# A change to a kernel

A Trainium2 kernel in raw Bass. Each change is traced through the code before it is run; then its result is given, and at the end why.

## The inputs

From the reference program:

~~~python
D_MODEL = 1024
BATCH = 1
SEQ = 256
DEPTH = 1
CHUNK = 64
D_MIX = D_MODEL
D_LRU = D_MIX // 2
D_SGU = D_MIX - D_LRU
LRU_HEADS = 8
LRU_HEAD_DIM = D_LRU // LRU_HEADS
CONV_WIDTH = 4
LRU_C = 8.0
SGU_HEADS = 8
SGU_HEAD_DIM = D_SGU // SGU_HEADS
SGU_BLOCK = 128
N_GROUPS = 4
EXPERTS_PER_GROUP = 8
N_EXPERTS = N_GROUPS * EXPERTS_PER_GROUP
TOP_K = 2
D_EXPERT = D_MODEL // 2
MOE_BLOCK = 512
EPS = 1e-6
DEPTH_2 = 2
HEAD_DIM = 64
A_HEADS = 8
B_HEADS = 4
C_HEADS = 4
A_WIDTH = A_HEADS * HEAD_DIM
B_WIDTH = B_HEADS * HEAD_DIM
C_WIDTH = C_HEADS * HEAD_DIM
MIX_WIDTH = A_WIDTH + B_WIDTH + C_WIDTH
MOBA_BLOCK = 256
MOBA_TOPK = 3
MOBA_QCHUNK = 128
RET_CHUNK = 256
MLSTM_CHUNK = 128
PAD_MULT = 256
CONV_K = 4
RMS_EPS = 1e-6
HEAD_NORM_EPS = 1e-5
ROPE_BASE = 10000.0
SPLIT_SIZES = [A_WIDTH] * 4 + [B_WIDTH] * 4 + [C_WIDTH] * 5 + [C_HEADS, C_HEADS]
N_IN = sum(SPLIT_SIZES)
_drawn_inputs = setup_inputs
def setup_inputs(seed=0):
    out = dict(first_inputs(seed))
    for name, value in second_inputs(seed + 1).items():
        if name != "x":
            out[name + "_2"] = value
    return out
def setup_inputs(seed=0):
    import zlib
    import numpy as np
    out = dict(_drawn_inputs(seed))
    spreads = {}
    factors = {'norm1_g': 2.972,
     'conv_b': 2.888,
     'gate_a_b': 44.829,
     'gate_i_b': 32.68,
     'sgu_ln_g': 14.647,
     'sgu_ln_b': 7.894,
     'sgu_b': 8.0,
     'norm2_g': 3.75,
     'router_group_b': 8.0,
     'router_expert_b': 23.737,
     'final_g': 10.508,
     'conv_b_2': 6.296,
     'ret_norm_w_2': 110.163,
     'mlstm_norm_w_2': 100.754,
     'final_norm_w_2': 24.297}
    for name, (base, spread) in spreads.items():
        noise = np.random.default_rng([zlib.crc32(name.encode()), seed]).standard_normal(out[name].shape)
        drawn = base * np.exp(spread * noise) if base else spread * noise
        out[name] = __import__('jax').numpy.asarray(drawn.astype(out[name].dtype))
    for name, factor in factors.items():
        out[name] = (out[name] * factor).astype(out[name].dtype)
    return out
~~~

## The kernel

This version passes the check below. Parts that the changes do not touch are left out, as marked.

~~~python
from contextlib import ExitStack
import numpy as np
import concourse.bass as bass
from concourse import mybir
F32 = mybir.dt.float32
F32R = mybir.dt.float32r
ALU = mybir.AluOpType
ACT = mybir.ActivationFunctionType
AX = mybir.AxisListType.X
T = 256
NS = 8
CAP = 64
# ... lines 13 to 33 left out
U_CQK, U_ROWS, U_RV, U_MV, U_CO, U_BR, U_AQ, U_AK, U_AV, U_AQ1, U_AK1, U_AV1, U_CG, U_BG, U_AG, U_OUT, NU = (
    0, 2, 3, 4, 5, 6, 8, 9, 10, 11, 12, 13, 14, 15, 16, 18, 22)
BY_TOKEN = (U_RV, U_MV, U_AV, U_AV1)
PIECES = [(l, u, i) for l in range(2) for u, i in
          [(u, i) for i in range(0 if l else 1, 4) for u in (0, 1)] + [(U_ROWS, 0)]
          + [(u, i) for u in range(3, U_OUT) for i in range(2)] + [(u, i) for v in (18, 20) for i in range(2) for u in (v, v + 1)]]
POOLED = tuple(n for n, (l, u, i) in enumerate(PIECES) if i == 1 and u in (4, 7, 10, 13))
def build(nc, p, out):
    pe, act, dve, pool, sp = nc.tensor, nc.scalar, nc.vector, nc.gpsimd, nc.sync
    with ExitStack() as ctx:
# ... lines 44 to 69 left out
        sb("both", NCONST - EARLY + 768 + 512 + 256 + 1024 + 2048 + 1152)
        (ring,) = overlay(ring=(NS - 2, 4096))
        raw0, hi0, raw1, hi1, raw2, hi2, raw3, hi3, HH, HL, YH, YL = overlay(
            raw0=(2048,), hi0=(2048,), raw1=(2048,), hi1=(2048,), raw2=(2048,), hi2=(2048,), raw3=(2048,), hi3=(2048,),
            HH=(8, T), HL=(8, T), YH=(8, T), YL=(8, T))
# ... lines 75 to 111 left out
        def ahead(U):
            return U % NU in (4, 5)
        def unit_place(U):
            if ahead(U):
                return (early0, early1)[U % NU - 4][:, :]
            return raw[U % 4][:, 0:1024 if U % NU == U_ROWS else 2048]
        def unit_source(U):
            return p["units"][U // NU, U % NU][:, 0:1024 if U % NU == U_ROWS else 2048]
        def unit_signal(U):
            return s_ahead[U % NU - 4] if ahead(U) else s_ring[U % 4]
        def unit_arrival(U):
            if ahead(U):
                return unit_signal(U), 16 * (U // NU + 1)
            return unit_signal(U), 16 * (len(turns_of[U % 4]) + sum(not ahead(x) for x in range(U % 4, U + 1, 4)))
# ... lines 126 to 142 left out
        s_hi, s_lo, s_lop, s_hh, s_hl, s_unit, s_sqx, s_sqy, s_st2, s_rt2, s_rs, s_rcT, s_xs = (
# ... lines 144 to 199 left out
        def first_sp():
            sp.dma_start(cols[:, :], p["cols"]).then_inc(s_cols, 16)
            sp.dma_start(cst[:, 0:FEW], p["cst"][:, 0:FEW]).then_inc(s_cst, 16)
            sp.dma_start(xT[:, :, :], p["x"]).then_inc(s_x, 16)
            for n in range(FIRST):
                if n == W_IN[0]:
                    sp.dma_start(place(n)[:, 0:4, :], stream[n][:, 0:4, :]).then_inc(s_ring[slot_of[n]], 16)
                else:
                    sp.dma_start(place(n), stream[n]).then_inc(s_ring[slot_of[n]], 16)
                if n == ADA[3]:
                    sp.dma_start(place(W_IN[0])[:, 4:8, :], stream[W_IN[0]][:, 4:8, :]).then_inc(s_more[slot_of[W_IN[0]]], 16)
            sp.dma_start(cst[:, FEW:EARLY], p["cst"][:, FEW:EARLY]).then_inc(s_b1, 16)
            sp.dma_start(scr[:, 0:3072], p["b1"]).then_inc(s_b1, 16)
            sp.dma_start(rows[:, :], p["rows"]).then_inc(s_b1, 16)
            sp.dma_start(rw[:, :, :], p["rw"]).then_inc(s_b1, 16)
        def slot_free(n, half=1):
            held = [m for m in turns_of[slot_of[n]] if m < n]
            if held:
                sp.wait_ge(*freed(held[-1], half))
            elif slot_of[n] == 7:
                sp.wait_ge(s_proj, 19)
        def stream_sp(first, last):
            for n in range(first, last):
                slot_free(n)
                sp.dma_start(place(n), stream[n]).then_inc(s_ring[slot_of[n]], 16)
        def experts_sp(first, last):
            for n in range(first, last):
                for m in range(first_load(n), first_load(n) + 6, 2):
                    if m in HALVED:
                        for half in range(2):
                            for x in (m, m + 1):
                                slot_free(x, half)
                                h = slice(4 * half, 4 * half + 4)
                                sp.dma_start(place(x)[:, h, :], stream[x][:, h, :]).then_inc((s_more if half else s_ring)[slot_of[x]], 16)
# ... lines 234 to 291 left out
        def mixer_pe():
# ... lines 293 to 454 left out
            both = oh.rearrange("p i n -> p (i n)")
            pe.matmul(bank[2][:, 128:192], con("low"), both, start=True, stop=False)
            pe.matmul(bank[2][:, 160:192], con("one", 0, 128), oh[:, 0, :], start=False, stop=True).then_inc(s_tok, 1)
            pe.matmul(bank[3][:, 256:320], con("one", 0, 128), both, start=True, stop=True).then_inc(s_tok, 1)
# ... lines 459 to 983 left out
        def overflow(length, again):
# ... lines 985 to 991 left out
            def one(ex):
# ... lines 993 to 1010 left out
                for i, name in enumerate(("expert_w1", "expert_w3")):
                    for half in range(2):
                        n = 2 * i + half
                        if n:
                            sp.wait_ge(r["by_pe"], 3 + n)
                        sp.dma_start(v3(wb, 4), p[name][bass.ds(ex, 1)].rearrange(
# ... lines 1017 to 1033 left out
                for half in range(2):
                    if half:
                        sp.wait_ge(r["by_pe"], 9)
                    else:
                        sp.wait_ge(r["by_pe"], 7)
                    sp.dma_start(v3(wb, 4), p["expert_w2"][bass.ds(ex, 1)].rearrange(
# ... lines 1040 to 1074 left out
        def second_block():
# ... lines 1076 to 1079 left out
            av, bcv = (v3(scr[:, 6672 + 1024 * i:7696 + 1024 * i], 2) for i in range(2))
            br, bt, tmp4 = (v3(scr[:, 8720 + 1024 * i:9744 + 1024 * i], 4) for i in range(3))
            squares = v3(scr[:, 3600:5648], 8)
            root, first, mean, rcol = (small[:, a:a + 2] for a in (314, 316, 318, 312))
            spread = v3(rt[:, :], 2)
            X1f, X2f = flat(X1[:, :, :]), flat(X2[:, :, :])
            ri, rf, ra, re = X2f[0:4, 0:T], X2f[0:4, T:2 * T], X2f[0:4, 2 * T:3 * T], X1f[0:4, 0:T]
            rw_, rv = rows[0:4, 384:640], rows[0:4, 640:896]
            rB, rg, rM = [X3[0:4, i, :] for i in range(3)]
            yb, em = br[:, 0:2, :], v3(rows[:, 384:896], 2)
            yc, den = cp[:, 0:2, 0:T], cp[:, 2:4, 0:T]
            nsq, nrt = (co, tmp4[:, 0:2, :]), (v3(X2f[:, 0:512], 2), tmp4[:, 2:4, :])
            hs = flat(hT[:, :, :])
            XA = [hs[:, 384 * i:384 * i + 384] for i in range(4)]
            XB = [hs[:, 1536:1920], rows[:, 0:384]]
            z8 = small[:, 64:128].rearrange("p (h n) -> p h n", h=8)
            RCOL, RS = (5, 10), (7, 12)
            def gc(l, i, n=1):
                return small[:, 240 + 8 * l + i:240 + 8 * l + i + n]
            def take(chain, n):
                for _ in range(n):
                    next(chain, None)
            def rows_of(u, i):
                if u == U_ROWS:
                    return 0, 8
                if u < 2:
                    return 2 * i, 2
                return (4 - 4 * i, 4) if u >= U_OUT else (4 * i, 4)
            def split_of(n):
                l, u, i = PIECES[n]
                U = NU * l + u
                k, c = rows_of(u, i)
                w = 128 if u == U_ROWS else T
                return U, [v3(x[:, 0:8 * w], 8)[:, k:k + c, :] for x in (unit_place(U), hi4[U % 4], lo4[U % 4])]
            def whole(l, u, k):
                return l == 0 and u < 2 and k < 2
            def made(l, u, k):
                if whole(l, u, k):
                    return unit_arrival(u)
                for n, (m, v, i) in enumerate(PIECES):
                    at, c = rows_of(v, i)
                    if (m, v) == (l, u) and at <= k < at + c:
                        pooled = sum(x in POOLED for x in range(n))
                        return (s_lop, pooled + 1) if n in POOLED else (s_lo, n - pooled + 1)
            def pieces_up_to(l, u, i):
                l, u = (l, u) if u < NU else (l + 1, u - NU)
                return max([n + 1 for n, (m, v, x) in enumerate(PIECES) if m < l or (m, v) == (l, u) and x <= i], default=0)
            def unit_bank(l, u):
                if u < 3 and l:
                    return bank[u]
                return bank[{0: 3, 1: 4, 2: 5, 3: 0, 4: 1}[u] if u < 5 and not l else 3 + u % 3]
            taken = {"high": 0, "low": 0, "pool": 0}
            def high(l, u, i=3):
                for N in range(taken["high"], pieces_up_to(l, u, i)):
                    U, (src, hi, _) = split_of(N)
                    act.wait_ge(*unit_arrival(U))
                    if ahead(U):
                        act.wait_ge(s_unit, U - 3)
                    act.activation(part(hi), src, ACT.Copy).then_inc(s_hi, 1)
                    taken["high"] = N + 1
            def low_half(e, N, signal):
                _, (src, hi, lo) = split_of(N)
                e.wait_ge(s_hi, N + 1)
                e.tensor_tensor(part(lo), src, hi, ALU.subtract).then_inc(signal, 1)
            def low(l, u, i=3):
                for N in range(taken["low"], pieces_up_to(l, u, i)):
                    if N not in POOLED:
                        low_half(dve, N, s_lo)
                    taken["low"] = N + 1
            def pool_low(l, u, i=3):
                for N in range(taken["pool"], pieces_up_to(l, u, i)):
                    if N in POOLED:
                        low_half(pool, N, s_lop)
                    taken["pool"] = N + 1
            def before_scale(l, k):
                return col("nw2", 8 + k) if l else gw[:, k:k + 1]
            def high_of(l, k):
                return act.activation(part(HH[:, k, :]), xT[:, k, :], ACT.Copy, scale=before_scale(l, k))
            def whole_of(k):
                return act.activation(yT[:, k, :], xT[:, k, :], ACT.Copy, scale=gw[:, k:k + 1])
            def low_of(l, k):
                return dve.scalar_tensor_tensor(part(HL[:, k, :]), xT[:, k, :], before_scale(l, k), HH[:, k, :], ALU.mult, ALU.subtract)
            def x_high(l, k):
                high_of(l, k).then_inc(s_hh, 1)
            def x_low(l, k):
                dve.wait_ge(s_hh, 8 * l + k + 1 if l else (k - 2) % 8 + 1)
                low_of(l, k).then_inc(s_hl, 1)
            def root_table():
                act.activation(trow[:, 0:1], E6, ACT.Sqrt)
            def residual_act():
                root_table()
                act.wait_ge(s_gw, 1)
                act.wait_ge(s_down, 2 * NP)
                high(0, 1, 1)
                act.wait_ge(s_add, 2)
                for k in range(2):
                    whole_of(k).then_inc(s_fin, 1)
                for k in range(2, 8, 2):
                    act.wait_ge(s_add, k + 2)
                    x_high(0, k)
                    x_high(0, k + 1)
                    if k < 6:
                        high(0, 1, k // 2 + 1)
                x_high(0, 0)
                x_high(0, 1)
            def residual_dve():
                add_dve(0)
                for k in range(2, 8, 2):
                    add_dve(k // 2)
                    low(0, 1, k // 2)
                    x_low(0, k)
                    x_low(0, k + 1)
                x_low(0, 0)
                x_low(0, 1)
            def again(signal):
                for k in range(8):
                    t = high_of(0, k)
                for k in range(2):
                    t = whole_of(k)
                t.then_inc(signal, 1)
                dve.wait_ge(signal, 1)
                for k in range(8):
                    low_of(0, k)
            def second_sp():
                for U in range(6, 2 * NU):
                    sp.wait_ge(s_unit, NU if ahead(U) else U - 3)
                    sp.dma_start(unit_place(U), unit_source(U)).then_inc(unit_signal(U), 16)
                for i in range(4):
                    sp.wait_ge(s_od, i + 1)
                    sp.dma_start(out[:, 2 * i:2 * i + 2, :], yT[:, 2 * i:2 * i + 2, :]).then_inc(s_out, 16)
                sp.wait_ge(s_out, 64)
            def second_pe():
                def start(l, u):
                    free = {8: (s_gm, 4 * l + 1), 9: (s_br, 2 * l + 1), 10: (s_br, 2 * l + 2),
                            11: (s_aq, 2 * l + 1), 12: (s_ak, 2 * l + 1), 13: (s_av, 4 * l + 2), 14: (s_aq, 2 * l + 2),
                            15: (s_ak, 2 * l + 2), 16: (s_av, 4 * l + 4), 17: (s_cg, l + 1), 18: (s_gm, 4 * l + 2),
                            19: (s_gm, 4 * l + 3), 20: (s_gm, 4 * l + 4), 21: (s_xo, 4 * l + 1)}
                    if l:
                        free |= {0: (s_aX, 25), 1: (s_aX, 29), 2: (s_aXT, 7), 3: (s_xo, 4), 4: (s_xo, 2), 5: (s_xo, 3),
                                 6: (s_bcv, 6), 7: (s_bcv, 8)}
                    else:
                        free |= {3: (s_add, 8), 4: (s_add, 8), 5: (s_gate, 2), 6: (s_cp, 1), 7: (s_cp, 2)}
                    if u in free:
                        pe.wait_ge(*free[u])
                    return unit_bank(l, u)
                def products(l, u, j, k, ps, first, last):
                    U = NU * l + u
                    wh, wl = v3(hi4[U % 4][:, :], 8), v3(lo4[U % 4][:, :], 8)
                    if u == U_ROWS:
                        wh, wl = v3(hi4[U % 4][:, 0:1024], 8), v3(lo4[U % 4][:, 0:1024], 8)
                    hi, lo = (YH, YL) if u >= U_OUT else (HH, HL)
                    if whole(l, u, k):
                        return pe.matmul(ps[:, T * j:T * j + T], v3(raw[U % 4][:, :], 8)[:, k, 128 * j:128 * j + 128], yT[:, k, :],
                                         start=first, stop=last, skip_group_check=True)
                    for a, (x, y) in enumerate(((wh, hi), (wh, lo), (wl, hi))):
                        if u in BY_TOKEN:
                            st, mv = y[:, k, 128 * j:128 * j + 128], x[:, k, :]
                        else:
                            st, mv = x[:, k, 128 * j:128 * j + 128], y[:, k, :]
                        t = pe.matmul(ps[:, T * j:T * j + T], part(st), part(mv), start=first and a == 0, stop=last and a == 2,
                                      skip_group_check=True)
                    return t
                def tile(l, u, j, order=tuple(range(8))):
                    ps = start(l, u) if j == 0 else unit_bank(l, u)
                    for i, k in enumerate(order):
                        if j == 0 and i % 4 == 0 and (u != U_ROWS or i == 0):
                            pe.wait_ge(*made(l, u, k))
                        t = products(l, u, j, k, ps, i == 0, i == 7)
                    if j == 1 or u == U_ROWS:
                        t.then_inc(s_unit, 1)
                def pair(l, u, order, piece, ready):
                    ps = [start(l, u), start(l, u + 1)]
                    for i, k in enumerate(order):
                        pe.wait_ge(*ready(k))
                        for x in range(2):
# ... lines 1255 to 1258 left out
                            if i == 7:
                                t.then_inc(s_unit, 1)
# ... lines 1261 to 1275 left out
                def spread_pe(value, half):
                    pe.wait_ge(s_rs, value)
                    pe.matmul(bank[6][:, T * half:T * half + T], con("one", 0, 128), rt[:, :], start=True, stop=True).then_inc(s_rcT, 1)
# ... lines 1279 to 1371 left out
                    if j == 0:
                        pe.wait_ge(s_rX, 8 * l + 8)
                    else:
                        pe.wait_ge(s_aX, 32 * l + 8 * j - 3)
                    for c, z in ((0, 128), (1, 256)):
                        for x in range(2):
                            o = 64 * x
                            t = pe.matmul(bank[x][:, 128 * c:128 * c + z], aq[o:o + 64, j, 128 * c:128 * c + 128],
                                          ak[o:o + 64, j, 0:z], start=True, stop=True, tile_position=(o, 0))
                            if c:
                                t.then_inc(s_aS, 1)
                def a_turn(l, h):
                    pe.wait_ge(s_aN, 24 * l + 3 * h + 3)
                    if h >= 2:
                        pe.wait_ge(s_aXT, 8 * l + h - 1)
                    if h == 0:
                        pe.wait_ge(s_mW, 8 * l + 8)
                    if h == 1:
                        pe.wait_ge(s_nA, 4 * l + 2)
                    for i in range(3):
                        t = pe.transpose(bank[(2, 6)[h % 2]][:, 128 * i:128 * i + 128], XA[h % 4][:, 128 * i:128 * i + 128], ident)
                    t.then_inc(s_aP, 1)
                def a_out(l, j):
                    c = T * (j % 2)
                    pe.wait_ge(s_aXT, 8 * l + 2 * j + 2)
                    if j == 0:
                        pe.wait_ge(s_nA, 4 * l + 4)
                    if j in (0, 2):
                        pe.wait_ge(s_av, 4 * l + j + 2)
                    if j == 2:
                        pe.wait_ge(s_ya, l + 1)
                    for i, a in ((0, 0), (1, 128)):
                        for x in range(2):
                            h, o = 2 * j + x, 64 * x
                            t = pe.matmul(bank[7][o:o + 64, c + a:c + T], av[:, i, 64 * h:64 * h + 64], XB[x][:, 256 * i:256 * i + T - a],
                                          start=i == 0, stop=i == 1)
                            if i:
                                t.then_inc(s_aO, 1)
                def h_ready(l):
                    return lambda k: (s_hl, 8 * l + k + 1) if l else (s_fin, k + 1) if k < 2 else (s_hl, k - 1)
                def y_ready(l):
                    return lambda k: (s_yl, 4 * l + (3, 3, 4, 4, 2, 2, 1, 1)[k])
                for l in range(2):
                    both = pair(l, 0, range(8), 2, h_ready(l))
# ... lines 1416 to 1422 stand in the diff
                        for k in range(8):
# ... lines 1424 to 1438 stand in the diff
                    tile(l, 5, 0)
                    if l == 0:
                        spread_pe(8, 1)
                    tile(l, 5, 1)
                    tile(l, 6, 0)
                    stabilisers(l)
                    tile(l, 6, 1)
                    m_rows(l, 0)
                    m_scores(l, 0)
                    tile(l, 7, 0)
                    m_rows(l, 1)
                    tile(l, 7, 1)
                    m_out(l, 0)
                    m_scores(l, 1)
                    tile(l, 8, 0)
                    tile(l, 8, 1)
                    m_out(l, 1)
                    tile(l, 9, 0)
                    r_scores(l, 0)
                    tile(l, 9, 1)
                    r_scores(l, 1)
                    norm_mean(l, 0)
                    tile(l, 10, 0)
                    r_out(l, 0)
                    norm_var(l, 0)
                    tile(l, 10, 1)
                    a_scores(l, 0)
                    r_out(l, 1)
                    tile(l, 11, 0)
                    a_scores(l, 1)
                    norm_mean(l, 1)
                    tile(l, 11, 1)
                    tile(l, 12, 0)
                    a_turn(l, 0)
                    a_turn(l, 1)
                    norm_var(l, 1)
                    tile(l, 12, 1)
                    tile(l, 13, 0)
                    a_turn(l, 2)
                    a_turn(l, 3)
                    a_scores(l, 2)
                    a_out(l, 0)
                    tile(l, 13, 1)
                    a_out(l, 1)
                    tile(l, 14, 0)
                    a_scores(l, 3)
                    tile(l, 14, 1)
                    tile(l, 15, 0)
                    a_turn(l, 4)
                    a_turn(l, 5)
                    tile(l, 15, 1)
                    tile(l, 16, 0)
                    a_out(l, 2)
                    tile(l, 16, 1)
                    a_turn(l, 6)
                    a_turn(l, 7)
                    tile(l, 17, 0)
                    a_out(l, 3)
                    tile(l, 17, 1)
                    late = (6, 7, 4, 5, 0, 1, 2, 3)
                    both = pair(l, U_OUT, late, 4, y_ready(l))
                    take(both, 8)
                    tile(l, 20, 0, late)
                    stats_pair(l, 0)
                    tile(l, 20, 1, late)
                    stats_pair(l, 1)
                    tile(l, 21, 0, late)
                    tile(l, 21, 1, late)
                    stats_pair(l, 2)
                stats_pair(1, 3)
                spread_pe(14, 0)
            def second_act():
                def scale_root(means, signal, value):
                    act.wait_ge(signal, value)
                    act.activation(root, means, ACT.Sqrt, bias=E6).then_inc(s_rt2, 1)
                def conv(l, j):
                    act.wait_ge(s_cp, 2 * l + j // 2 + 1)
                    act.activation(cc[:, j, :], cp[:, j, 3:3 + T], ACT.Identity, bias=col("cb2", 4 * l + j),
                                   scale=col("cw2", 16 * l + 12 + j)).then_inc(s_cc0, 1)
                def conv_silu(l, j):
                    act.wait_ge(s_tap[j], 3 * l + 3)
                    act.activation(cc[:, j, :], cc[:, j, :], ACT.Silu).then_inc(s_cc, 1)
                def gate_start(l):
                    act.wait_ge(s_gate, 23 * l + 4)
                    act.activation(ra, rf, ACT.Abs).then_inc(s_gabs, 1)
                    act.wait_ge(s_gabs, 2 * l + 1)
                    act.activation(re, ra, ACT.Exp, scale=-1.0).then_inc(s_gabs, 1)
                def by_token(l, dst, u, half, signal):
                    U = NU * l + u
                    act.wait_ge(s_unit, U + 1)
                    act.wait_ge(s_rs, RCOL[l])
                    for i in range(2):
                        act.activation(dst[:, i, T * half:T * half + T], unit_bank(l, u)[:, T * i:T * i + T], ACT.Copy,
                                       scale=rcol[:, i:i + 1]).then_inc(signal, 1)
                def stab_exp(l):
                    act.wait_ge(s_stab, l + 1)
                    act.activation(flat(em), bank[6][:, :], ACT.Exp, scale=-1.0).then_inc(s_em, 1)
                def m_exp(l, h):
                    for i, (a, z) in enumerate(((0, 256), (256, 384))):
                        act.wait_ge(s_mW, 8 * l + 2 * h + i + 1)
                        if h == 0 and i == 0:
                            act.wait_ge(s_gc, l + 1)
                        act.activation(X1[:, h % 2, a:z], X1[:, h % 2, a:z], ACT.Exp, bias=gc(l, 4 * i + h)).then_inc(s_mE, 1)
                def m_den(l, j):
                    act.wait_ge(s_mO, 4 * l + 2 * j + 2)
                    act.activation(den[:, j, :], bank[7][:, T:2 * T], ACT.Abs).then_inc(s_den, 1)
                def r_copy(l):
                    act.wait_ge(s_rO, 4 * l + 4)
                    act.activation(flat(yb), bank[7][:, :], ACT.Copy).then_inc(s_yb, 1)
                def norm_square(l, i):
                    act.wait_ge(s_nV, 11 * l + (7 if i else 2))
                    act.activation(nsq[i], yb if i else yc, ACT.Square).then_inc(s_nA, 1)
                def norm_root(l, i):
                    act.wait_ge(s_nM, 4 * l + 2 * i + 2)
                    act.activation(flat(nrt[i]), bank[6 + i][:, :], ACT.Sqrt, bias=E5).then_inc(s_nA, 1)
                def a_exp(l, h):
                    slope, X, z = 2.0 ** -(h + 1), XA[h % 4], z8[:, h, :]
                    act.wait_ge(s_aX, 32 * l + 4 * h + 4)
                    act.activation(X[:, 0:128], X[:, 0:128], ACT.Exp, bias=z[:, 2:3], scale=slope, accum_out=z[:, 4:5])
                    act.activation(X[:, 128:384], X[:, 128:384], ACT.Exp, bias=z[:, 3:4], scale=slope,
                                   accum_out=z[:, 5:6]).then_inc(s_aE, 1)
                def a_turned(l, h):
                    act.wait_ge(s_aP, 8 * l + h + 1)
                    if h >= 2:
                        act.wait_ge(s_aO, 8 * l + h - 1)
                    act.activation(XB[h % 2], bank[(2, 6)[h % 2]][:, 0:384], ACT.Copy).then_inc(s_aXT, 1)
                def a_copy(l):
                    act.wait_ge(s_aO, 8 * l + 4)
                    act.activation(flat(yT[:, 0:2, :]), bank[7][:, :], ACT.Copy).then_inc(s_ya, 1)
                def gate(l, name):
                    n = ("co", "bg", "ag0", "ag1").index(name)
                    dst = (co, bg, ag[:, 0:2, :], ag[:, 2:4, :])[n]
                    act.wait_ge(s_gm, 4 * l + n + 1)
                    act.activation(flat(dst), flat(dst), ACT.Sigmoid if n == 0 else ACT.Silu).then_inc(s_gs, 1)
                def gate_c(l):
                    act.wait_ge(s_cg, l + 1)
                    act.activation(flat(cg), flat(cg), ACT.Silu).then_inc(s_cgs, 1)
                def y_high(l, n):
                    k = (6, 4, 0, 2)[n]
                    act.wait_ge(*((s_yn, 2 * l + 1), (s_yn, 2 * l + 2), (s_yg, 2 * l + 1), (s_yg, 2 * l + 2))[n])
                    if l and n == 0:
                        act.wait_ge(s_unit, NU)
# ... lines 1581 to 1584 left out
                for l in range(2):
# ... lines 1586 to 1644 left out
                    high(l, 16)
                    a_exp(l, 6)
                    a_exp(l, 7)
                    a_turned(l, 4)
                    a_turned(l, 5)
                    high(l, 17)
                    gate_c(l)
                    a_turned(l, 6)
                    a_turned(l, 7)
                    gate(l, "bg")
                    high(l, 19, 0)
                    y_high(l, 0)
                    gate(l, "ag0")
                    y_high(l, 1)
                    high(l, 19)
                    y_high(l, 2)
                    gate(l, "ag1")
                    y_high(l, 3)
                    high(l, 21)
                    root_table()
                    for i in range(4):
                        if l or i < 3:
                            act.wait_ge(s_xo, 4 * l + i + 1)
                            act.activation(squares[:, 2 * i:2 * i + 2, :], xT[:, 2 * i:2 * i + 2, :], ACT.Square).then_inc(s_sqy, 1)
                            for k in (2 * i, 2 * i + 1):
                                if l:
                                    act.activation(yT[:, k, :], xT[:, k, :], ACT.Copy, scale=col("fn", k)).then_inc(s_fin, 1)
                                else:
                                    x_high(1, k)
                            if l == 0 and i:
                                high(0, NU + 1, (0, 1, 3)[i])
                scale_root(bank[6][:, 0:2], s_st2, 3)
            def second_pool():
                def rope(l, i):
                    a = 2 * i
                    pool.wait_ge(s_late, 16)
                    pool.wait_ge(s_br, 2 * l + i + 1)
                    pool.tensor_tensor(tmp4[:, a, :], br[:, a + 1, :], con("sin"), ALU.mult).then_inc(s_ropp, 1)
                    pool.tensor_tensor(tmp4[:, a + 1, :], br[:, a + 1, :], con("cos"), ALU.mult).then_inc(s_ropp, 1)
                for l in range(2):
                    pool_low(l, 7)
                    rope(l, 0)
                    rope(l, 1)
                    pool_low(l, 21)
            def second_dve():
                def scaled(l, u, dst, signal):
                    U = NU * l + u
                    dve.wait_ge(s_unit, U + 1)
                    dve.tensor_tensor(dst, v3(unit_bank(l, u)[:, :], 2), rs[:, :].unsqueeze(1).broadcast_to([128, 2, T]), ALU.mult).then_inc(signal, 1)
                def taps(l, j):
                    for i, tap in enumerate((2, 1, 0)):
                        if i:
                            dve.wait_ge(s_tap[j], 3 * l + i)
                        else:
                            dve.wait_ge(s_cc0, 4 * l + j + 1)
                        dve.scalar_tensor_tensor(cc[:, j, :], cp[:, j, tap:tap + T], col("cw2", 16 * l + 4 * tap + j), cc[:, j, :],
                                                 ALU.mult, ALU.add).then_inc(s_tap[j], 1)
                        yield
                def gate_chain(l):
                    g, U = 23 * l, NU * l + U_ROWS
                    dve.wait_ge(s_rs, RS[l])
                    dve.wait_ge(s_unit, U + 1)
                    dve.tensor_tensor(ri, unit_bank(l, U_ROWS)[0:4, 0:T], rs[0:4, :], ALU.mult).then_inc(s_gate, 1)
                    dve.tensor_tensor(rf, unit_bank(l, U_ROWS)[32:36, 0:T], rs[32:36, :], ALU.mult).then_inc(s_gate, 1)
                    yield
                    dve.wait_ge(s_gate, g + 2)
                    dve.tensor_scalar(ri, ri, col("gbi", l)[0:4, :], None, ALU.add).then_inc(s_gate, 1)
                    dve.tensor_scalar(rf, rf, col("gbf", l)[0:4, :], None, ALU.add).then_inc(s_gate, 1)
                    yield
                    dve.wait_ge(s_gabs, 2 * l + 2)
                    for _ in log1p_dve(re, ra, rw_, rv, s_gate, g + 4):
                        yield
                    dve.wait_ge(s_gate, g + 18)
                    dve.scalar_tensor_tensor(rf, rf, 0.0, ra, ALU.min, ALU.subtract).then_inc(s_gate, 1)
                    yield
                    dve.wait_ge(s_gate, g + 19)
                    dve.tensor_tensor_scan(rB, con("one")[0:4, :], rf, 0.0, ALU.mult, ALU.add).then_inc(s_gate, 1)
                    yield
                    dve.wait_ge(s_gate, g + 20)
                    dve.tensor_tensor(rg, ri, rB, ALU.subtract).then_inc(s_gate, 1)
                    yield
                    dve.wait_ge(s_gate, g + 21)
                    dve.tensor_tensor_scan(rM, rg, rg, 0.0, ALU.max, ALU.max).then_inc(s_gate, 1)
                    yield
                    dve.wait_ge(s_gate, g + 22)
                    dve.tensor_tensor(rB, rB, rM, ALU.add).then_inc(s_gate, 1)
                    yield
                def gate_columns(l):
                    dve.wait_ge(s_gcT, l + 1)
                    dve.tensor_copy(gc(l, 0, 8), bank[2][:, 0:8]).then_inc(s_gc, 1)
                def rope(l, i):
                    a, c = 2 * i, 8 * l + 4 * i
                    dve.wait_ge(s_br, 2 * l + i + 1)
                    dve.tensor_tensor(bt[:, a, :], br[:, a, :], con("cos"), ALU.mult).then_inc(s_rope, 1)
                    dve.tensor_tensor(bt[:, a + 1, :], br[:, a, :], con("sin"), ALU.mult).then_inc(s_rope, 1)
                    yield
                    dve.wait_ge(s_ropp, 4 * l + 2 * i + 1)
                    dve.wait_ge(s_rope, c + 1)
                    dve.tensor_tensor(bt[:, a, :], bt[:, a, :], tmp4[:, a, :], ALU.subtract).then_inc(s_rope, 1)
                    dve.wait_ge(s_ropp, 4 * l + 2 * i + 2)
                    dve.wait_ge(s_rope, c + 2)
                    dve.tensor_tensor(bt[:, a + 1, :], bt[:, a + 1, :], tmp4[:, a + 1, :], ALU.add).then_inc(s_rope, 1)
                    yield
                def m_log(l, h):
                    ps = bank[2][:, T * (h % 2):T * (h % 2) + T]
                    dve.wait_ge(s_late, 16)
                    dve.wait_ge(s_mM, 4 * l + 2 * (h // 2) + 2)
                    if h >= 2:
                        dve.wait_ge(s_mX, 4 * l + h - 1)
# ... lines 1754 to 1838 left out
                    dve.wait_ge(s_yh, 4 * l + n + 1)
                    dve.tensor_tensor(part(flat(YL[:, k:k + 2, :])), flat(yT[:, k:k + 2, :]), flat(YH[:, k:k + 2, :]),
                                      ALU.subtract).then_inc(s_yl, 1)
                def x_scale(k):
                    dve.wait_ge(s_sqx, 12)
                    dve.wait_ge(s_rs, 9)
                    dve.scalar_tensor_tensor(xT[:, k, :], xT[:, k, :], col("fg", k), rstd[:, :], ALU.mult, ALU.mult).then_inc(s_xs, 1)
                def on_diagonals(scale, value):
                    dve.wait_ge(s_rs, value)
                    dve.tensor_tensor(spread, ident.unsqueeze(1).broadcast_to([128, 2, 128]), scale.unsqueeze(2).broadcast_to([128, 2, 128]),
                                      ALU.mult).then_inc(s_rs, 1)
                def rows_of_scale(value):
                    dve.wait_ge(s_rcT, value)
                    dve.tensor_copy(rs[:, :], bank[6][:, 0:T]).then_inc(s_rs, 1)
                def scale(l):
                    dve.memset(cp[:, :, 0:3], 0.0).then_inc(s_fill, 1)
                    if l:
                        dve.wait_ge(s_rt2, 3)
                        dve.reciprocal(rcol, root).then_inc(s_rs, 1)
                        on_diagonals(rcol, 10)
                        yield
                        rows_of_scale(3)
                        yield
                    else:
                        dve.wait_ge(s_rt2, 1)
                        dve.reciprocal(first, root).then_inc(s_rs, 1)
                        dve.wait_ge(s_rs, 1)
                        dve.tensor_tensor(mean, first, first, ALU.mult).then_inc(s_rs, 1)
                        dve.wait_ge(s_rs, 2)
                        dve.tensor_tensor(mean, mean, bank[7][:, 1:4:2], ALU.mult).then_inc(s_rs, 1)
                        yield
                        dve.wait_ge(s_rt2, 2)
                        dve.reciprocal(rcol, root).then_inc(s_rs, 1)
                        dve.wait_ge(s_rs, 4)
                        dve.tensor_tensor(rcol, rcol, first, ALU.mult).then_inc(s_rs, 1)
                        on_diagonals(rcol, 5)
                        yield
                        rows_of_scale(1)
                        yield
                        on_diagonals(first, 1)
                        yield
                        dve.wait_ge(s_rcT, 2)
                        dve.tensor_copy(rstd[:, :], bank[6][:, T:2 * T]).then_inc(s_rs, 1)
                        yield
                def conv_in(l, u):
                    U = NU * l + u
                    dve.wait_ge(s_fill, l + 5)
                    dve.wait_ge(s_unit, U + 1)
                    dve.tensor_tensor(cp[:, 2 * u:2 * u + 2, 3:3 + T], v3(unit_bank(l, u)[:, :], 2), rs[:, :].unsqueeze(1).broadcast_to([128, 2, T]),
                                      ALU.mult).then_inc(s_cp, 1)
                def residual(l, i):
                    U = NU * l + U_OUT + i
                    dve.wait_ge(s_unit, U + 1)
                    if l == 0:
                        dve.wait_ge(s_xs, 8)
                    dve.tensor_tensor(flat(xT[:, 2 * i:2 * i + 2, :]), unit_bank(l, U_OUT + i)[:, :], flat(xT[:, 2 * i:2 * i + 2, :]),
                                      ALU.add).then_inc(s_xo, 1)
                for l in range(2):
                    one = scale(l)
                    if l == 0:
                        low(l, 2)
                        take(one, 1)
                        low(l, 3, 0)
                        take(one, 1)
                        low(l, 3)
                        take(one, 1)
                    else:
                        low(l, 2)
                        take(one, 1)
                        low(l, 3)
                        take(one, 1)
                    chain = gate_chain(l)
                    take(chain, 1)
                    conv_in(l, 0)
                    conv_in(l, 1)
                    take(chain, 1)
                    low(l, 4)
                    take(one, 1)
                    low(l, 5)
                    tap = [taps(l, j) for j in range(4)]
                    take(chain, 2)
                    for j in range(4):
                        take(tap[j], 1)
                        take(chain, 2)
                    low(l, 6)
                    for j in range(4):
                        take(tap[j], 1)
                        take(chain, 2)
                    take(one, 1)
                    for j in range(4):
                        take(tap[j], 1)
                        take(chain, 2)
                    take(chain, 9)
                    scaled(l, U_CO, co, s_gm)
                    low(l, 7, 0)
                    gate_columns(l)
                    low(l, 7)
                    m_log(l, 0)
                    m_log(l, 1)
# ... lines 1938 to 1945 left out
                    take(turn, 2)
# ... lines 1947 to 1949 left out
                    take(den0, 3)
                    scaled(l, U_BR + 1, br[:, 2:4, :], s_br)
                    turn = rope(l, 1)
                    take(turn, 2)
# ... lines 1954 to 1956 left out
                    take(den1, 3)
# ... lines 1958 to 1969 left out
                    take(mn, 2)
# ... lines 1971 to 1973 left out
                    take(mn, 2)
# ... lines 1975 to 1986 left out
                    take(rn, 4)
# ... lines 1988 to 2017 left out
                    for i in range(4):
                        residual(l, i)
                        if l == 0:
                            x_low(1, 2 * i)
                            x_low(1, 2 * i + 1)
                            if i:
                                low(0, NU + 1, (0, 0, 1, 2)[i])
# ... lines 2025 to 2051 left out
        for e in (pe, act, dve, pool, sp):
# ... lines 2053 to 2055 left out
        for U in range(4):
            sp.wait_ge(*freed(max(turns_of[U])))
            if U == 2:
                sp.wait_ge(s_sct, 4 * NP)
            sp.dma_start(unit_place(U), unit_source(U)).then_inc(unit_signal(U), 16)
        sp.wait_ge(*freed(max(turns_of[5])))
        for U in (4, 5):
            sp.dma_start(unit_place(U), unit_source(U)).then_inc(unit_signal(U), 16)
        sp.wait_ge(*freed(max(turns_of[6])))
        sp.dma_start(late[:, :], p["cst"][:, EARLY:]).then_inc(s_late, 16)
# ... lines 2066 to 2107 left out
def kernel(**inputs):
# ... lines 2109 to 2154 left out
    arrays = {
# ... lines 2156 to 2161 left out
        "units": np.stack([np.concatenate([loads(a, [(at, 128 if u == U_ROWS else T) for u, at in enumerate(UNITS)]),
# ... lines 2163 to 2172 left out
~~~

## The check

Each version is built for the chip and then run in the instruction-level simulator with its race detector on. The run must end, and the outputs must be finite and agree with the reference within bounds. A version can fail by a data race, a semaphore race, a deadlock, NaN or inf, wrong values, a read of memory that it has not written, or a refusal by the build. The simulator fills memory that was never written with NaN and refuses most reads of bytes that still belong to an earlier tile.

## Change 1, to the kernel above

~~~diff
--- before.py
+++ after.py
@@ -1416,7 +1416,7 @@
                     if l:
                         take(both, 4)
                         stats_pair(0, 3)
-                        take(both, 4)
+                        take(both, 2)
                     else:
                         take(both, 6)
                         pe.wait_ge(s_gw, 11)
@@ -1424,15 +1424,11 @@
                             pe.wait_ge(s_sqx, 8 + k // 2 + 1)
                             t = sum_squares(bank[7], k, sums[:, k, :])
                         t.then_inc(s_st2, 1)
-                        take(both, 2)
-                    if l == 0:
-                        pe.wait_ge(s_hl, 8)
+                    pe.wait_ge(s_hl, 8 * l + 8)
                     tile(l, 2, 0)
-                    if l == 0:
-                        spread_pe(6, 0)
+                    spread_pe(11 if l else 6, 0)
+                    take(both, 2)
                     tile(l, 3, 0)
-                    if l:
-                        spread_pe(11, 0)
                     tile(l, 3, 1)
                     tile(l, 4, 0)
                     tile(l, 4, 1)
~~~

### Trace

1. The diff, in order.
   - Layer 1: the second `take(both, 4)` becomes `take(both, 2)`.
   - Layer 0: the `take(both, 2)` after the sum-of-squares loop goes.
   - `pe.wait_ge(s_hl, 8 * l + 8)` now stands in both layers.
   - `spread_pe` (bank 6, `s_rs`, `s_rcT`) runs straight after `tile(l, 2, 0)`: value 6 stays for layer 0, and value 11 moves ahead of `tile(1, 3, 0)`.
   - `take(both, 2)`, the last two k of units 0 and 1, follows `spread_pe`.

2. Is the new `s_hl` wait reachable? At l=1 it asks for 16. `x_low` increments 8 times in `residual_dve` and 8 times in `x_low(1, 0..7)`. The last of these follows `residual(0, 3)`, which needs unit 21, and unit 21 precedes layer 1 on the PE queue. Reachable.

3. Are eight k still made? Layer 0: 6 + 2. Layer 1: 4 + 2 + 2. Each pair still reaches `i == 7`, where `t.then_inc(s_unit, 1)` fires for x=0 and then x=1.

4. Does the moved spread wait on something later on PE? At l=1, `s_rs` 11 comes from `on_diagonals(rcol, 10)`, after `s_rt2` 3, which rests on the statistics of `stats_pair(0, 3)`. That call stands before tile 2. DVE reaches it after `low(1, 2)`, with no `s_unit` wait. At l=0, `s_rs` 6 likewise has no `s_unit` wait in `scale`. Where ACT's `scale_root` calls stand is left out, so no cycle is shown.

5. Banks. At l=0 `unit_bank` gives 3, 4, 5, 0, 1 for units 0 to 4; at l=1 units 0, 1, 2 use banks 0, 1, 2 and unit 3 uses bank 3. The open pair groups and tile 2 are in different banks, and the Trainium skill's PSUM page limits a group's bit clearing to its own bank and quadrants. Bank 6 is not among these. This place closes.

6. The order of `s_unit` increments. `tile` increments at `j == 1 or u == U_ROWS`, so tile 2 increments at j=0. Before: unit 0 gives 1, unit 1 gives 2, unit 2 gives 3. Now unit 2 gives 1, unit 0 gives 2, unit 1 gives 3. Layer 1: unit 24 gives 23, unit 22 gives 24, unit 23 gives 25. The total after three units is unchanged, the intermediate meaning is not.

7. Which waits read the intermediate values?
   - `conv_in(0, 0)` waits for 1, but `gate_chain` earlier on DVE waits for 3, which covers all three units.
   - `second_sp` at U=6 waits for 3, and U=7 for 4. At U=28 it waits for 25. All of these are past the permutation.
   - `high`: `if ahead(U): act.wait_ge(s_unit, U - 3)`. U=4 waits for 1, U=5 for 2, U=26 for 23, U=27 for 24. All four lie inside it.

8. What does U=4's wait guard? `split_of` writes `hi4[U % 4]`, which is `hi4[0]`, the buffer that holds unit 0's high half. `unit_arrival(4)` is its own `s_ahead` transfer into `early0`, issued before the second block, so it says nothing of unit 0. The value 1 formerly meant that unit 0's matmuls had finished. It now means that unit 2's have, while unit 0 still lacks k=6 and 7.

9. Do those late products read `hi4[0]`? `products(0, 0, j, k, ...)` takes `wh = v3(hi4[0], 8)` for k=6, 7 (`whole` covers only k<2). Piece i=1 of unit 4 covers `rows_of` 4 to 7, so its ACT copy overwrites exactly those rows. PE meanwhile stands in `spread_pe(6, 0)` and then issues `take(both, 2)`. U=5 has the same fault: value 2 means that unit 0 is done, but unit 1 still reads `hi4[1]`.

10. Could another edge order them? DVE's `low(0, 4)` comes after the `s_unit` 3 wait, but it follows the ACT copy of unit 4's first piece and skips the second (`POOLED`), so it cannot hold them back. ACT's call of `high(0, 4)` is in omitted lines; an earlier ACT wait on DVE's `s_gate` or `s_cp` would shield it there. The explicit `U - 3` guard is the only printed edge for this reuse. At l=1 the same holds for U=26 with `hi4[2]`, the buffer of unit 22: value 23 now comes from unit 24.

11. Could it hang first? U=5 needs 2, which lies behind `spread_pe(6, 0)`. It would hang only if ACT made that high half before its second `scale_root`; the deciding lines are left out, so this ranks lower. A reordered value is not a semaphore race either, since every `s_unit` increment is PE's and in program order.

12. Weighing: the strongest fault is ACT overwriting `hi4[0]` or `hi4[1]` while PE still has to read them, with no printed order. The race detector would be expected to report it before any wrong value is compared. A hang is the second possibility.

Verdict before the run: it fails with a data race (chance of passing: 9 in 100).

### Result

The version failed with a data race.

~~~text
RaceCondition: Single-core race (core 0)
READ(hi0) without proper synchronization with prior op WRITE(hi0) which is Activation instruction #225, but this READ is only synchronized with Activation instructions through #222.
Prior Instruction I-6904 : ACT Activation wait:S[s_unit]>=1 out=[dt.float32r@hi0_set+1024:[[2048, 128], [1, 1024]]] in=[dt.float32@early0_set+1024:[[2048, 128], [1, 1024]], 0, 1, 0] func=ActivationFunctionType.Copy  update:S[s_hi]++1
Current Instruction I-4370 :  PE Matmult wait:S[s_lo]>=5 out=[dt.float32@bank3_set:[[512, 128], [1, 256]]] in=[dt.float32r@HH_set+1536:[[2048, 128], [1, 256]], dt.float32r@hi0_set+1536:[[2048, 128], [1, 128]]] start_tensor_calc=False stop_tensor_calc=False tile_size=(128, 128) tile_position=(0, 0) 
~~~

## Trying a fix

Steps 8 and 9 found it: I-6904 is unit 4's second piece, admitted by `s_unit` 1, now unit 2's increment. I-4370 is unit 0's late k=6 product in bank 3. Each ahead unit needs its predecessor's shifted value: 2, 3, 24, 25, hence `U - 2`.

~~~diff
--- before.py
+++ after.py
@@ -1135,5 +1135,5 @@
                     act.wait_ge(*unit_arrival(U))
                     if ahead(U):
-                        act.wait_ge(s_unit, U - 3)
+                        act.wait_ge(s_unit, U - 2)
                     act.activation(part(hi), src, ACT.Copy).then_inc(s_hi, 1)
                     taken["high"] = N + 1
~~~

The guard now covers units 0, 1, 22 and 23 before their high buffers are reused; the low halves follow through `s_hi`. The risk is a deadlock behind the spread. I-4370 follows `spread_pe(6, 0)`, whose chain includes the second root, and it is ordered only through Activation #222, so that root precedes #225. Layer 1 rests on left-out ACT lines but likely has the same order. Other printed `s_unit` waits already cover all three units. Chance of passing: 88 in 100.

The patched version passed the check.

The run confirms that `U - 2` cures the reported race: the guard asks for exactly the last reader of each high buffer, no more. It is a little wider than the race: rows 0 to 3 of each such buffer had no read left after tile 2's increment, so the first piece of each ahead unit did not need the higher value. The run, not made on a chip, ended without a hang; the forecast for layer 1 guessed at left-out ACT lines. In layer 0 the message places only unit 4's second piece after the second root; the call that makes its first piece is left out, and only the clean end shows that it does not hang. "Other printed `s_unit` waits already cover all three units" is false of `conv_in`, which waits for 1 and 2 in layer 0 and for 23 and 24 in layer 1; `gate_chain`'s earlier waits for 3 and 25 cover these reads.

## Why change 1 failed

The rule comes from the code and the message: `U - 3` certifies unit U - 4 only while that unit's increment of `s_unit` is among the first U - 3, as it is when PE increments `s_unit` in unit order. That order protected the kernel before the change. A chip could be harmed too: the Trainium skill's overview page says that engines run in parallel and synchronize only through semaphores, so unit 0's products could use unit 4's weights. Not run on a chip.

The trace in hindsight. The verdict was right, and by the true cause. Steps 6 to 9 decided it: the permuted order, the guard value, and rows 4 to 7 of `hi4[0]` against k=6 and 7. Step 7's list is incomplete: `conv_in(0, 1)`, `conv_in(1, 0)` and `conv_in(1, 1)` also wait for values inside the permuted ranges, and `gate_chain` covers them as it does `conv_in(0, 0)`. Steps 4, 10 and 11 rested on omitted ACT lines. The result settles step 10 for unit 4: nothing there shielded the read. The patched version speaks against step 11's hang: its guards for U=4 and U=5, values 2 and 3, both lie behind `spread_pe(6, 0)`, and it ends. The faults named at U=5 and U=26, and the like one at U=27, whose wait step 7 only lists, are likely and were not reported; the patched version waits for 3, 24 and 25 there, so it has none of them.

To carry over. When a change reorders the work that increments a shared progress counter, list every wait whose value falls inside the permuted range and recheck which finished result or last reader of a buffer that value now certifies, and whether an earlier wait on the same engine covers the rest.
